# A change to a kernel

A Trainium2 kernel in raw Bass. Each change is traced through the code before it is run; then its result is given, and at the end why.

## The inputs

From the reference program:

~~~python
D_MODEL = 2048
BATCH = 1
SEQ = 256
DEPTH = 2
D_MIX = D_MODEL
ATTN_WIDTH = D_MIX // 2
ATTN_HEAD_DIM = 128
ATTN_HEADS = ATTN_WIDTH // ATTN_HEAD_DIM
ROPE_DIM = ATTN_HEAD_DIM // 4
ROPE_THETA = 500000.0
MOBA_BLOCK = 256
MOBA_TOPK = 3
Q_CHUNK = 16
SSD_WIDTH = D_MIX - ATTN_WIDTH
SSD_HEAD_DIM = 64
SSD_HEADS = SSD_WIDTH // SSD_HEAD_DIM
SSD_GROUPS = 2
SSD_STATE = 128
SSD_CONV = 4
SSD_CHUNK = 128
CONV_DIM = SSD_WIDTH + 2 * SSD_GROUPS * SSD_STATE
IN_DIM = 3 * ATTN_WIDTH + SSD_WIDTH + CONV_DIM + SSD_HEADS
D_FF = 4 * D_MODEL
NORM_EPS = 1e-6
kernel_name = "hymba_moba_ssd_sandwich_trunk"
_drawn_inputs = setup_inputs
def setup_inputs(seed: int = 0) -> dict:
    key = jax.random.key(seed)
    ks = jax.random.split(key, 18)
    f32 = jnp.float32
    def normal(k, shape, scale):
        return jax.random.normal(k, shape, f32) * scale
    def gain(k, shape):
        return 1.0 + 0.05 * jax.random.normal(k, shape, f32)
    x = jax.random.normal(ks[0], (BATCH, SEQ, D_MODEL), f32)
    offset = jax.random.randint(ks[1], (BATCH, 1), 0, 4096, dtype=jnp.int32)
    positions = offset + jnp.arange(SEQ, dtype=jnp.int32)[None, :]
    dt_init = jnp.exp(jax.random.uniform(ks[9], (DEPTH, SSD_HEADS), f32,
                                         math.log(1e-3), math.log(1e-1)))
    dt_bias = dt_init + jnp.log(-jnp.expm1(-dt_init))
    a_log = jnp.log(jax.random.uniform(ks[10], (DEPTH, SSD_HEADS), f32, 1.0, 16.0))
    return {
        "x": x,
        "positions": positions,
        "pre_mix_norm": gain(ks[2], (DEPTH, D_MODEL)),
        "post_mix_norm": gain(ks[3], (DEPTH, D_MODEL)),
        "pre_mlp_norm": gain(ks[4], (DEPTH, D_MODEL)),
        "post_mlp_norm": gain(ks[5], (DEPTH, D_MODEL)),
        "w_in": normal(ks[6], (DEPTH, D_MODEL, IN_DIM), D_MODEL ** -0.5),
        "conv_w": normal(ks[7], (DEPTH, SSD_CONV, CONV_DIM), SSD_CONV ** -0.5),
        "conv_b": normal(ks[8], (DEPTH, CONV_DIM), 0.01),
        "dt_bias": dt_bias,
        "a_log": a_log,
        "d_skip": gain(ks[11], (DEPTH, SSD_HEADS)),
        "attn_out_norm": gain(ks[12], (DEPTH, ATTN_WIDTH)),
        "ssd_out_norm": gain(ks[13], (DEPTH, SSD_WIDTH)),
        "w_out": normal(ks[14], (DEPTH, D_MIX, D_MODEL), D_MIX ** -0.5),
        "w_up": normal(ks[15], (DEPTH, D_MODEL, D_FF), D_MODEL ** -0.5),
        "w_down": normal(ks[16], (DEPTH, D_FF, D_MODEL), D_FF ** -0.5),
    }
def setup_inputs(seed=0):
    import zlib
    import numpy as np
    out = dict(_drawn_inputs(seed))
    spreads = {}
    factors = {'conv_b': 6.096}
    for name, (base, spread) in spreads.items():
        noise = np.random.default_rng([zlib.crc32(name.encode()), seed]).standard_normal(out[name].shape)
        drawn = base * np.exp(spread * noise) if base else spread * noise
        out[name] = __import__('jax').numpy.asarray(drawn.astype(out[name].dtype))
    for name, factor in factors.items():
        out[name] = (out[name] * factor).astype(out[name].dtype)
    return out
~~~

## The kernel

This version passes the check below. Parts that the changes do not touch are left out, as marked.

~~~python
from contextlib import ExitStack
import numpy as np
import concourse.bass as bass
from concourse import mybir
ALU = mybir.AluOpType
ACT = mybir.ActivationFunctionType
AX = mybir.AxisListType
F32 = mybir.dt.float32
F32R = mybir.dt.float32r
I32 = mybir.dt.int32
BF16 = mybir.dt.bfloat16
P = 128
DEPTH, D, SEQ, DFF = 2, 2048, 256, 8192
TT = SEQ // P
KT = D // P
HEADS, DH, ROPE, THETA = 8, 128, 32, 500000.0
HALF = ROPE // 2
AW = HEADS * DH
SH, SP_, SG, SN, TAPS = 16, 64, 2, 128, 4
SW = SH * SP_
CONV = SW + 2 * SG * SN
EPS = 1e-6
NEG = -3e38
RING = 4
CK = 2
# ... lines 26 to 31 stand in the diff
QB = DFF // QUARTERS // CB
NB = B_MLP + QUARTERS * 2 * QB
MIX_SLOTS = B_MLP * NC
COL_Q, COL_K, COL_V, COL_Z, COL_XBC = 0, AW, 2 * AW, 3 * AW, 3 * AW + SW
COL_DT = COL_XBC + CONV
NCT = CONV // P
G_MIX, G_MLP, G_ATTN, G_SSD = 0, KT, 2 * KT, 2 * KT + AW // P
G_TAP = G_SSD + SW // P
G_BIAS = G_TAP + TAPS * NCT
NPRM = G_BIAS + NCT
# ... lines 42 to 59 left out
AD_SSDT = [87, 89, 94, 95]
ATTNT_BANK, SSDT_BANK = [0, 1, 3, 0], [2, 2, 2, 3]
X_SUM, X_MS, X_INV, X_EPS, Y_SUM, Y_MS, Y_INV, A_MS, A_INV, S0_MS, S0_INV, S1_MS, S1_INV = range(13)
NST = 13
# ... lines 64 to 70 stand in the diff
def is_first(q, i):
    return type(q) is int and type(i) is int and q == 0 and i == 0
def leaves(b):
    return NC * (b + 1) + AHEAD - 1
def trunk(nc, x, positions, pre_mix_norm, post_mix_norm, pre_mlp_norm, post_mlp_norm, w_in, conv_w,
          conv_b, dt_bias, a_log, d_skip, attn_out_norm, ssd_out_norm, w_out, w_up, w_down, out):
    ctx = ExitStack()
    with ctx:
        def sb(name, shape, dt=F32):
            return ctx.enter_context(nc.sbuf_tensor(name, shape, dt))
# ... lines 81 to 84 left out
        a_hi = sb("a_hi", [P, KT, SEQ], F32R)
        a_lo = sb("a_lo", [P, KT, SEQ], F32R)
        u_hi = sb("u_hi", [P, KT, SEQ], F32R)
        u_lo = sb("u_lo", [P, KT, SEQ], F32R)
        ybuf = sb("ybuf", [P, TT * D])
        xbcT = sb("xbcT", [P, NCT, SEQ])
        x_tok = sb("x_tok", [P, TT, SW])
        v_tok = sb("v_tok", [P, TT, AW])
        zg = sb("zg", [P, D])
        b_tok = sb("b_tok", [P, SG, SN])
# ... lines 95 to 102 stand in the diff
        cmask = sb("cmask", [P, P], BF16)
        ident_b = sb("ident_b", [P, P], BF16)
        ones = sb("ones", [P, P])
        cosT = sb("cosT", [ROPE, SEQ])
        sinT = sb("sinT", [ROPE, SEQ])
# ... lines 108 to 110 left out
        row = sb("row", [P, 3, SH])
        row_all = sb("row_all", [P, DEPTH + 1, 3, SH])
        minus_half = sb("minus_half", [P, 2])
        freq = sb("freq", [ROPE, 2])
        sq = sb("sq", [P, TT, 4])
        ysq = sb("ysq", [P, TT, 4])
        st = sb("st", [P, NST, TT])
        dts = sb("dts", [P, 8, TT, SH])
        adt_hi = sb("adt_hi", [P, TT, SH], F32R)
        adt_lo = sb("adt_lo", [P, TT, SH], F32R)
        decay = sb("decay", [P, 2, SH])
        mx = sb("mx", [P, 4])
# ... lines 123 to 127 left out
        M = [ctx.enter_context(nc.psum_tensor(f"M{i}", [P, CB], F32)) for i in range(4)]
        qk = ybuf[:, :].rearrange("p (h s) -> p h s", s=SEQ)
        attn = ybuf[:, 0:TT * AW].rearrange("p (h t d) -> p h t d", t=TT, d=DH)
        y = ybuf[:, :].rearrange("p (t n) -> p t n", t=TT)
# ... lines 132 to 147 stand in the diff
        junk = cbm[:, :, :].rearrange("p a n -> p (a n)")
        up_banks = 2 * QB * QUARTERS
        per = dict(
            hi_ready=NB * NC,
            split_done=NB * NC,
            mm_done=NB * NC,
            x_ready=16,
# ... lines 155 to 157 left out
            prm_ready=1, wdt_landed=16, wdt_hi_ready=1, wdt_ready=1,
# ... lines 159 to 162 left out
            sega_hi=8, sega_ready=8, seg_mm=8, sege_ready=8, segm_ready=8, yd_mm=8, yoff_mm=2,
            y_added=4, yoff_mul=2, yoff_added=2,
            rope_swapped=8, rope_mul=8, rope_cos=8, rope_ready=8,
            score_mm=4, nmax_ready=4, probs_ready=4, pt_mm=4, pt_a=4, pt_v=4, pv_mm=4, attn_out=4,
# ... lines 167 to 173 stand in the diff
            dve_chain=DVE_LINKS,
        )
        sem = {n: ctx.enter_context(nc.semaphore(n)) for n in per}
        raw_landed = [ctx.enter_context(nc.semaphore(f"raw_landed{s}")) for s in range(RING)]
        acc_free = [ctx.enter_context(nc.semaphore(f"acc_free{i}")) for i in range(2)]
        names = ["const_step", "const_ready", "ident_ready", "prm_landed", "out_norms_landed", "row_landed", "row_ready", "pos_landed",
# ... lines 180 to 182 left out
        once = {n: ctx.enter_context(nc.semaphore(n)) for n in names}
        def upto(name, l, n):
            return sem[name], l * per[name] + n
        def chunk(b, c):
            return b * NC + c
# ... lines 188 to 191 left out
        def heads8(a, t, g):
            return a[:, t, g * CB:(g + 1) * CB].rearrange("p (h n) -> p h n", h=SH // SG)
        def per_head(a, g):
            n = SH // SG
# ... lines 196 to 199 left out
        def load_x(engine, c):
            engine.dma_start(x_sb[:, :, c * CB:(c + 1) * CB],
                             x[0, :, c * CB:(c + 1) * CB].rearrange("(t p) n -> p t n", p=P))\
                .then_inc(x_landed[c], 16)
        def load_parameters(engine, landed, r0, n, a):
            engine.dma_start(probs[r0:r0 + n, 0:DEPTH * P].rearrange("r (l n) -> r l n", n=P),
                             a.rearrange("l (r n) -> r l n", n=P)).then_inc(once[landed], 16)
        @block.sync
        def _(sp):
            def load(b, c, src):
                sp.wait_ge(sem["split_done"], chunk(b, c) + 1)
                sp.dma_start(raw[:, c % RING].rearrange("p (k n) -> p k n", k=CK),
                             src.rearrange("(k p) n -> p k n", p=P)).then_inc(raw_landed[c % RING], 16)
# ... lines 213 to 219 stand in the diff
                        load_block(l * NB + b0 + i, w_in, l, 0, i * CB + c0)
                with sp.Fori(0, B_MLP - B_OUT) as i:
                    load_block(l * NB + B_OUT + i, w_out, l, 0, i * CB)
                with sp.Fori(0, QUARTERS) as q:
                    with sp.Fori(0, QB) as i:
                        load_block(l * NB + q * (2 * QB) + i + B_MLP, w_up, l, 0, q * (QB * CB) + i * CB)
                    with sp.Fori(0, QB) as i:
                        load_block(l * NB + q * (2 * QB) + i + (B_MLP + QB), w_down, l, q * (QB * CB), i * CB)
            for c in range(AHEAD):
                load(DEPTH * NB, c, w_in[0, c * CK * P:(c + 1) * CK * P, COL_XBC:COL_XBC + CB])
            for c in range(4):
                sp.wait_ge(*upto("x_ready", DEPTH, 2 * (c + 1)))
                for t in range(TT):
                    sp.dma_start(out[0, t * P:(t + 1) * P, c * CB:(c + 1) * CB],
                                 x_sb[:, t, c * CB:(c + 1) * CB]).then_inc(once["out_landed"], 16)
            for s in range(RING):
                sp.wait_ge(raw_landed[s], 16 * (2 * DEPTH * NB + (1 if s < AHEAD else 0)))
            sp.wait_ge(once["out_landed"], 16 * 4 * TT)
        @block.gpsimd
        def _(pool):
            step, ready = once["const_step"], once["const_ready"]
            pool.memset(ident[:], 0.0).then_inc(step, 1)
# ... lines 242 to 245 left out
            pool.affine_select(out=ident[:], in_=ident[:], compare_op=ALU.not_equal, fill=1.0, base=0,
                               pattern=[[-1, P]], channel_multiplier=1).then_inc(once["ident_ready"], 1)
            load_parameters(pool, "out_norms_landed", G_ATTN, AW // P, attn_out_norm)
            load_parameters(pool, "out_norms_landed", G_SSD, SW // P, ssd_out_norm)
# ... lines 250 to 256 stand in the diff
            pool.memset(wdt_w, 0.0).then_inc(step, 1)
            pool.memset(ones[:], 1.0).then_inc(ready, 1)
            pool.memset(convr[:, :, :, 0:TAPS - 1], 0.0).then_inc(ready, 1)
            pool.wait_ge(step, 5)
            pool.affine_select(out=tri[:], in_=tri[:], compare_op=ALU.is_ge, fill=0.0, base=0,
                               pattern=[[1, P]], channel_multiplier=-1).then_inc(ready, 1)
            pool.affine_select(out=low_w, in_=low_w, compare_op=ALU.is_gt, fill=0.0, base=0,
# ... lines 264 to 269 stand in the diff
                pool.dma_start(row_all[:, 0:DEPTH, i], a.partition_broadcast(P)).then_inc(once["row_landed"], 16)
            pool.wait_ge(step, 7)
# ... lines 272 to 279 stand in the diff
            pool.tensor_scalar(cosT[:], tab_turn, -2.0, 1.0, ALU.mult, ALU.add).then_inc(once["table_ready"], 1)
            pool.memset(row_all[:, DEPTH], 0.0).then_inc(once["row_ready"], 1)
            pool.wait_ge(once["row_landed"], 16 * 3)
            pool.tensor_copy(row[:], row_all[:, 0]).then_inc(once["row_ready"], 1)
            pool.wait_ge(once["row_ready"], 2)
            with pool.Fori(0, DEPTH) as l:
                def power(name, n, k_out, k_in, waited, w_n):
# ... lines 287 to 293 stand in the diff
                for i in range(TT * SG):
                    t, g = divmod(i, SG)
                    pool.tensor_tensor(heads8(ys, t, g), heads8(x_tok, t, g), per_head(row[:, 2], g),
# ... lines 297 to 306 left out
                def rope_cos(r):
                    pool.wait_ge(*upto("rope_swapped", l, r + 1))
                    pool.wait_ge(once["table_ready"], 1)
                    pool.tensor_tensor(qk[0:ROPE, 2 * r:2 * r + 2], qk[0:ROPE, 2 * r:2 * r + 2],
                                       cosT[:].unsqueeze(1).broadcast_to([ROPE, 2, SEQ]),
# ... lines 312 to 320 left out
                power("y", 1, Y_INV, Y_MS, "y_ms", 1).then_inc(sem["y_inv"], 1)
                pool.wait_ge(once["prm_copied"], DEPTH)
                pool.wait_ge(*upto("xT_ready", l, 16))
                pool.tensor_copy(row[:].rearrange("p i n -> p (i n)"),
                                 row_all[:].rearrange("p l i n -> p (l i n)")[:, bass.ds(l * (3 * SH) + 3 * SH, 3 * SH)])
                pool.tensor_copy(prm[:], prm_next[:].rearrange("p l n -> p (l n)")[:, bass.ds(l * NPRM, NPRM)])\
                    .then_inc(sem["prm_ready"], 1)
                power("y", 2, Y_INV, Y_MS, "y_ms", 2).then_inc(sem["y_inv"], 1)
        @block.scalar
        def _(act):
            act.dma_start(tab_pos.bitcast(I32), positions[0].partition_broadcast(ROPE))\
# ... lines 332 to 341 stand in the diff
                act.wait_ge(raw_landed[c % RING], (b * (NC // RING) + c // RING + 1) * 16)
                act.wait_ge(sem["mm_done"], chunk(b, c) + 1)
                act.activation(w_hi[:, c % RING], raw[:, c % RING], ACT.Copy).then_inc(sem["hi_ready"], 1)
            round_hi(0, 0)
            act.wait_ge(once["prm_mm"], DEPTH)
            act.activation(prm[:], M[2][:, 0:NPRM], ACT.Copy).then_inc(sem["prm_ready"], 1)
            round_hi(0, 1)
# ... lines 349 to 354 stand in the diff
                def square(in_, total, extra=0):
                    if squares[0] or extra:
                        act.wait_ge(*upto("squared", l, squares[0] + extra))
                    act.activation(junk, in_, ACT.Square, accum_out=total).then_inc(sem["squared"], 1)
                    squares[0] += 1
                def load_gain(gains):
                    act.dma_start(zg[:], gains[bass.ds(l, 1)].rearrange("a n -> (a n)").partition_broadcast(P))\
                        .then_inc(sem["gain_landed"], 16)
                def x_hi(n, j, gain):
                    act.wait_ge(*upto("xT_mm", l, 8 * n + j + 1))
                    for kk in range(2):
                        k = 2 * j + kk
                        ins = act.activation(a_hi[:, k], M[j % 4][:, kk * SEQ:(kk + 1) * SEQ], ACT.Copy,
                                             scale=prm[:, gain + k:gain + k + 1])
                    ins.then_inc(sem["xT_hi"], 1)
                def x_squares(n, c):
                    act.wait_ge(*upto("x_ready", l, 8 * n + 2 * c + 2))
# ... lines 372 to 381 left out
                def to_hi(name, n, j, bank, gain):
                    act.wait_ge(*upto(name + "_mm", l, n))
                    for kk in range(2):
                        k = 2 * j + kk
                        ins = act.activation(u_hi[:, k], M[bank][:, kk * SEQ:(kk + 1) * SEQ], ACT.Copy,
                                             scale=prm[:, gain + k:gain + k + 1])
                    ins.then_inc(sem[name + "_hi"], 1)
                act.wait_ge(*upto("prm_ready", l, 1))
                for slot in range(AHEAD, MIX_SLOTS + AHEAD):
                    b, c = divmod(slot, NC)
# ... lines 392 to 398 stand in the diff
                    if slot == AD_DT:
                        act.wait_ge(*upto("dt_abs", l, 1))
                        act.activation(dts[:, DT_EXP], dts[:, DT_ABS], ACT.Exp, scale=-1.0)\
                            .then_inc(sem["dt_exp"], 1)
                        act.activation(row[:, 1], row[:, 1], ACT.Exp).then_inc(sem["row_exp"], 1)
                    if slot == AD_DECAY:
                        act.wait_ge(*upto("decay_mm", l, 1))
                        act.activation(decay[:].rearrange("p a n -> p (a n)"), M[0][:, 0:2 * SH], ACT.Exp)\
                            .then_inc(sem["decay_ready"], 1)
                    for i in range(3):
                        if slot == leaves(i) + 3:
                            act.wait_ge(*upto("conv_step", l, 16 * (i + 1)))
                            act.activation(xbcT[:, 4 * i:4 * i + 4], xbcT[:, 4 * i:4 * i + 4], ACT.Silu)\
                                .then_inc(sem["silu_ready"], 1)
                    for i in range(TT * SG):
                        if slot == AD_XTOK + i:
                            t, g = divmod(i, SG)
                            act.wait_ge(*upto("xtok_mm", l, i + 1))
                            act.activation(x_tok[:, t, g * CB:(g + 1) * CB], M[i][:], ACT.Copy)\
                                .then_inc(sem["xtok_ready"], 1)
                    if slot == AD_CB:
                        act.wait_ge(*upto("btok_mm", l, 1))
                        act.activation(b_tok[:].rearrange("p g n -> p (g n)"), M[0][:, 0:SG * SN], ACT.Copy)\
                            .then_inc(sem["btok_ready"], 1)
                    if slot == AD_STATE:
                        act.wait_ge(*upto("state_mm", l, 1))
                        act.activation(wk[:, 2], M[0][:], ACT.Copy)
                        act.activation(wk[:, 3], M[3][:], ACT.Copy).then_inc(sem["state_ready"], 1)
# ... lines 427 to 432 left out
                    for p in range(4):
                        if slot == AD_SOFT[p]:
                            act.wait_ge(*upto("nmax_ready", l, p + 1))
                            for hh in range(2):
                                o = hh * 3 * P
                                act.activation(probs[:, o:o + 2 * P], M[0][:, hh * 2 * P:(hh + 1) * 2 * P],
                                               ACT.Exp, bias=mx[:, 2 * hh + 1:2 * hh + 2], scale=DH ** -0.5,
# ... lines 440 to 444 left out
                        if slot == AD_PT[p]:
                            act.wait_ge(*upto("pt_mm", l, p + 1))
                            act.activation(probsT[:, 0:3 * P], M[1][:, 0:3 * P], ACT.Copy).then_inc(sem["pt_a"], 1)
                    for i in range(2):
                        if slot == leaves(B_V + i):
                            act.wait_ge(*through(l, B_V + i))
                            for t in range(TT):
                                act.activation(v_tok[:, t, i * CB:(i + 1) * CB], acc[(B_V + i) % 2][t][:], ACT.Copy,
                                               scale=st[:, X_INV, t:t + 1]).then_inc(acc_free[(B_V + i) % 2], 1)
                    for g in range(SG):
                        if slot == leaves(B_Z + g):
                            act.wait_ge(*through(l, B_Z + g))
                            for t in range(TT):
                                act.activation(zs[:, t, g * CB:(g + 1) * CB], acc[(B_Z + g) % 2][t][:], ACT.Silu,
                                               scale=st[:, X_INV, t:t + 1]).then_inc(acc_free[(B_Z + g) % 2], 1)
# ... lines 460 to 483 left out
                def up_pair(q, i):
                    for j in range(2):
# ... lines 486 to 498 left out
                        for k in range(2):
                            n = q * (2 * QB) + i * 4 + (2 * j + k)
                            act.wait_ge(*upto("u_sq", l, n + 1))
                            act.activation(wk[:, k], acc[1 - j][k][:], ACT.Relu).then_inc(acc_free[1 - j], 1)
# ... lines 503 to 531 left out
        def _(pe):
            pe.wait_ge(once["ident_ready"], 1)
            pe.wait_ge(once["prm_landed"], 16 * 4)
            pe.wait_ge(once["out_norms_landed"], 16 * 2)
            for l in range(DEPTH):
                pe.transpose(M[2 + l][:, 0:NPRM], probs[0:NPRM, l * P:(l + 1) * P], ident[0:NPRM, 0:NPRM])\
                    .then_inc(once["prm_mm"], 1)
            def take(b, c):
                pe.wait_ge(sem["split_done"], RING + 1 + chunk(b, c))
            def token_chunk(c, par, s_hi, s_lo):
                for kk in range(CK):
                    k = c * CK + kk
                    wh, wl = (w[:, c % RING, kk * CB:(kk + 1) * CB] for w in (w_hi, w_lo))
# ... lines 545 to 551 left out
            def feature_chunk(c, par, lo_ready=None):
# ... lines 553 to 556 left out
                if lo_ready:
                    for kk in range(CK):
                        k = c * CK + kk
                        for m in range(CB // P):
                            pe.matmul(o(m), w(w_hi, kk, m), a_hi[:, k], start=(k == 0 and m % 2 == 0), stop=False,
                                      skip_group_check=True)
                            pe.matmul(o(m), w(w_lo, kk, m), a_hi[:, k], start=False, stop=False,
                                      skip_group_check=True)
                    pe.wait_ge(*lo_ready)
                    for kk in range(CK):
                        for m in range(CB // P):
                            ins = pe.matmul(o(m), w(w_hi, kk, m), a_lo[:, c * CK + kk], start=False, stop=False,
# ... lines 569 to 571 left out
                for kk in range(CK):
                    k = c * CK + kk
                    for m in range(CB // P):
                        pe.matmul(o(m), w(w_hi, kk, m), a_hi[:, k], start=(k == 0 and m % 2 == 0), stop=False,
                                  skip_group_check=True)
                        pe.matmul(o(m), w(w_hi, kk, m), a_lo[:, k], start=False, stop=False, skip_group_check=True)
                        ins = pe.matmul(o(m), w(w_lo, kk, m), a_hi[:, k], start=False, stop=(k == KT - 1),
                                        skip_group_check=True)
                ins.then_inc(sem["mm_done"], 1)
            with pe.Fori(0, DEPTH) as l:
                def x_turn(n, j):
                    if j % 2 == 0:
                        pe.wait_ge(*upto("x_ready", l, 8 * n + j + 2))
                    if j >= 4:
                        pe.wait_ge(*upto("xT_ready", l, 8 * n + j - 3))
                    for kk in range(2):
                        for t in range(TT):
                            k = 2 * j + kk
                            ins = pe.transpose(M[j % 4][:, kk * SEQ + t * P:kk * SEQ + (t + 1) * P],
# ... lines 591 to 597 stand in the diff
                    ins.then_inc(sem["diag_mm"], 1)
# ... lines 599 to 608 stand in the diff
                    for t in range(TT):
                        ins = pe.transpose(M[1][:, t * P:(t + 1) * P], dtT[:, t * P:(t + 1) * P], ident[:])
                    ins.then_inc(sem["dt_turned"], 1)
                def decays():
                    pe.wait_ge(*upto("adt_ready", l, 1))
                    pe.wait_ge(*upto("inv_row_ready", l, 1))
                    pe.matmul(M[0][:, 0:SH], low[:].bitcast(F32), dts[:, A_DT, 0], start=True, stop=True)
                    pe.matmul(M[0][:, SH:2 * SH], tri[:], dts[:, A_DT, 1], start=True, stop=True)\
                        .then_inc(sem["decay_mm"], 1)
                def x_tokens(i):
# ... lines 619 to 621 left out
                    for k in range(4):
                        ins = pe.transpose(M[i][:, k * P:(k + 1) * P], xbcT[:, 4 * g + k, t * P:(t + 1) * P],
                                           ident[:])
                    ins.then_inc(sem["xtok_mm"], 1)
                def b_tokens_and_cb():
# ... lines 627 to 629 left out
                    for g in range(SG):
                        ins = pe.transpose(M[0][:, g * P:(g + 1) * P], xbcT[:, nx + g, 0:P], ident[:])
# ... lines 632 to 638 left out
                def states():
                    pe.wait_ge(*upto("btok_ready", l, 1))
                    pe.wait_ge(*upto("xdd_ready", l, 2))
                    for g in range(SG):
                        ins = pe.matmul(M[3 * g][:], b_tok[:, g], wk[:, 2 + g], start=True, stop=True)
# ... lines 644 to 690 left out
                def probs_turn(p):
# ... lines 692 to 696 left out
                    for hh in range(2):
                        for i in range(3):
                            ins = pe.transpose(M[1 + 2 * hh][:, i * P:(i + 1) * P],
                                               probs[:, (3 * hh + i) * P:(3 * hh + i + 1) * P], ident[:])
                    ins.then_inc(sem["pt_mm"], 1)
                def values(p):
# ... lines 703 to 705 left out
                    for hh in range(2):
                        h = 2 * p + hh
                        v0, v1 = (v_tok[:, t, h * DH:(h + 1) * DH] for t in range(TT))
# ... lines 709 to 715 left out
                def attn_turn(j):
# ... lines 717 to 720 left out
                    for kk in range(2):
                        for t in range(TT):
                            ins = pe.transpose(M[ATTNT_BANK[j]][:, kk * SEQ + t * P:kk * SEQ + (t + 1) * P],
                                               attn[:, 2 * j + kk, t, :], ident[:])
                    ins.then_inc(sem["attnT_mm"], 1)
                def ssd_turn(j):
# ... lines 727 to 730 left out
                        pe.wait_ge(*upto("attnT_ready", l, 3))
                    for kk in range(2):
                        for t in range(TT):
                            k = 2 * j + kk
# ... lines 735 to 740 stand in the diff
                    b, c = divmod(slot, NC)
                    if c == 0:
                        pe.wait_ge(*left(l, b, 0))
                    take(l * NB + b, c)
# ... lines 745 to 750 left out
                    elif b < B_OUT:
                        token_chunk(c, b % 2, a_hi, a_lo)
# ... lines 753 to 782 left out
                    if slot in PE_ATTNT:
                        attn_turn(PE_ATTNT.index(slot))
                def up_pair(q, i):
# ... lines 786 to 791 stand in the diff
                        for c in range(NC):
                            take(l * NB + q * (2 * QB) + i * 2 + (B_MLP + j), c)
                            hi_first = first and c == 0
# ... lines 795 to 799 left out
                def down_pair(q, i):
                    for j in range(2):
                        pe.wait_ge(*left(l, B_MLP + QB + j, 0, q * QB + i))
                        for c in range(NC):
# ... lines 804 to 816 left out
        def _(dve):
            dve.memset(mx[:], 0.0).then_inc(sem["split_done"], RING)
            dve.memset(rs[:], 0.0).then_inc(sem["u_sq"], 2)
            tstep = [0]
            def tlink(ins):
                tstep[0] += 1
                ins.then_inc(once["table_step"], 1)
                dve.wait_ge(once["table_step"], tstep[0])
            def split_lo(b, c):
                dve.wait_ge(sem["hi_ready"], chunk(b, c) + 1)
                dve.tensor_tensor(w_lo[:, c % RING], raw[:, c % RING], w_hi[:, c % RING].bitcast(F32),
                                  ALU.subtract).then_inc(sem["split_done"], 1)
# ... lines 829 to 833 left out
            dve.wait_ge(once["ident_ready"], 1)
# ... lines 835 to 837 left out
            dve.wait_ge(once["pos_landed"], 16)
# ... lines 839 to 847 left out
            dve.tensor_scalar(tab_angle, tab_angle, 3.1415925, -3.1415925, ALU.min, ALU.max)\
                .then_inc(once["table_angle"], 1)
            for c in range(AHEAD):
                split_lo(0, c)
            dve.wait_ge(sem["prm_ready"], 1)
            for l in range(DEPTH):
                dve.tensor_copy(prm_next[:, l], M[2 + (l + 1) % DEPTH][:, 0:NPRM]).then_inc(once["prm_copied"], 1)
            with dve.Fori(0, DEPTH) as l:
                links = [0]
                def link(ins):
                    links[0] += 1
                    ins.then_inc(sem["dve_chain"], 1)
                    dve.wait_ge(*upto("dve_chain", l, links[0]))
# ... lines 861 to 868 left out
                def x_mean(squares):
                    dve.wait_ge(*upto("squared", l, squares))
                    link(dve.tensor_reduce(st[:, X_SUM], sq[:], AX.X, ALU.add))
                    dve.tensor_scalar(st[:, X_MS], st[:, X_SUM], 1.0 / D, EPS, ALU.mult, ALU.add)\
                        .then_inc(sem["x_ms"], 1)
                def to_lo(name, n, j, bank, gain):
                    dve.wait_ge(*upto(name + "_hi", l, n))
                    for kk in range(2):
                        k = 2 * j + kk
                        ins = dve.scalar_tensor_tensor(u_lo[:, k], M[bank][:, kk * SEQ:(kk + 1) * SEQ],
                                                       prm[:, gain + k:gain + k + 1], u_hi[:, k].bitcast(F32),
                                                       ALU.mult, ALU.subtract)
                    ins.then_inc(sem[name + "_ready"], 1)
                def y_mean(squares):
                    dve.wait_ge(*upto("squared", l, squares))
                    link(dve.tensor_reduce(st[:, Y_SUM], ysq[:], AX.X, ALU.add))
                    if squares == SQ_Y0:
                        ins = dve.tensor_scalar(st[:, Y_MS], st[:, Y_SUM], 1.0 / D, EPS, ALU.mult, ALU.add)
                    else:
                        ins = dve.scalar_tensor_tensor(st[:, Y_MS], st[:, Y_SUM], 1.0 / D, st[:, X_EPS],
                                                       ALU.mult, ALU.add)
                    ins.then_inc(sem["y_ms"], 1)
                def update_x(n, c):
                    cols = slice(c * CB, (c + 1) * CB)
                    if c == 0:
                        dve.wait_ge(*upto("y_inv", l, n + 1))
                    for t in range(TT):
                        dve.wait_ge(*(upto("y_gained", l, 2 * c + t + 1) if n else left(l, B_OUT + c, t + 1)))
                        dve.scalar_tensor_tensor(x_sb[:, t, cols], y[:, t, cols], st[:, Y_INV, t:t + 1],
                                                 x_sb[:, t, cols], ALU.mult, ALU.add).then_inc(sem["x_ready"], 1)
# ... lines 899 to 906 left out
                    for j in NORM_BEHIND.get(slot, ()):
                        x_lo(n, j, gain)
                def dt_steps():
# ... lines 910 to 917 stand in the diff
                    link(dve.tensor_scalar(dts[:, DT_TMP], dts[:, DT_EXP], 2.0, None, ALU.add))
                    link(dve.reciprocal(dts[:, DT_TMP], dts[:, DT_TMP]))
                    link(dve.tensor_tensor(dts[:, DT_S], dts[:, DT_EXP], dts[:, DT_TMP], ALU.mult))
                    link(dve.tensor_tensor(dts[:, DT_S2], dts[:, DT_S], dts[:, DT_S], ALU.mult))
                    link(dve.tensor_scalar(dts[:, DT], dts[:, DT_S2], 1.0 / 17, None, ALU.mult))
                    for k in (15, 13, 11, 9, 7, 5, 3):
                        link(dve.scalar_tensor_tensor(dts[:, DT], dts[:, DT], 1.0 / k, dts[:, DT_S2],
                                                      ALU.add, ALU.mult))
                    link(dve.scalar_tensor_tensor(dts[:, DT], dts[:, DT], 1.0, dts[:, DT_S], ALU.add, ALU.mult))
                    link(dve.tensor_scalar(dts[:, DT_TMP], dts[:, DT_IN], 0.0, None, ALU.max))
                    link(dve.scalar_tensor_tensor(dts[:, DT], dts[:, DT], 2.0, dts[:, DT_TMP], ALU.mult, ALU.add))
                    dve.wait_ge(*upto("row_exp", l, 1))
                    link(dve.scalar_tensor_tensor(dts[:, A_DT], dts[:, DT], -1.0,
                                                  row[:, 1].unsqueeze(1).broadcast_to([P, TT, SH]),
                                                  ALU.mult, ALU.mult))
                    dve.tensor_copy(adt_hi[:], dts[:, A_DT]).then_inc(sem["adt_hi_ready"], 1)
                    dve.wait_ge(*upto("adt_hi_ready", l, 1))
                    dve.tensor_tensor(adt_lo[:], dts[:, A_DT], adt_hi[:].bitcast(F32), ALU.subtract)\
                        .then_inc(sem["adt_ready"], 1)
                def conv(b, k):
                    n0 = 16 * b + 8 * k
                    dve.wait_ge(*left(l, b, k + 1))
                    for tap in range(TAPS - 1, -1, -1):
                        for m in range(2):
                            ct = 4 * b + 2 * k + m
                            n = n0 + 2 * (TAPS - 1 - tap) + m
                            src = convr[:, k, m, tap:tap + SEQ]
                            wt = prm[:, G_TAP + tap * NCT + ct:G_TAP + tap * NCT + ct + 1]
                            if tap == TAPS - 1:
                                ins = dve.tensor_scalar(xbcT[:, ct], src, wt, prm[:, G_BIAS + ct:G_BIAS + ct + 1],
                                                        ALU.mult, ALU.add)
                            else:
                                dve.wait_ge(*upto("conv_step", l, n - 1))
                                ins = dve.scalar_tensor_tensor(xbcT[:, ct], src, wt, xbcT[:, ct],
                                                               ALU.mult, ALU.add)
# ... lines 953 to 957 left out
                for slot in range(AHEAD, MIX_SLOTS + AHEAD):
                    b, c = divmod(slot, NC)
# ... lines 960 to 967 left out
                    if slot == AD_DIAG:
                        dve.wait_ge(*upto("x_inv", l, 1))
                        for t in range(TT):
# ... lines 971 to 977 stand in the diff
                            dve.wait_ge(*through(l, i))
                            dve.wait_ge(*upto("inv_row_ready", l, 1))
                            for k in range(2):
                                r = (i - B_Q) * 2 + k
                                dst = convr[:, k, :, TAPS - 1:] if i < B_Q else qk[:, 2 * r:2 * r + 2]
# ... lines 983 to 991 left out
                    if slot == AD_XDT:
                        for i in range(TT * SG):
                            t, g = divmod(i, SG)
                            dve.wait_ge(*upto("skip_done", l, i + 1))
                            dve.tensor_tensor(heads8(x_tok, t, g), heads8(x_tok, t, g), per_head(dts[:, DT, t], g),
                                              ALU.mult).then_inc(sem["xdt_ready"], 1)
                    if slot == AD_XDT + 1:
                        dve.wait_ge(*upto("xdt_ready", l, 4))
                        dve.wait_ge(*upto("decay_ready", l, 1))
                        for g in range(SG):
                            dve.tensor_tensor(wk[:, 2 + g].rearrange("p (h n) -> p h n", n=SP_),
                                              heads8(x_tok, 0, g), per_head(decay[:, 0], g), ALU.mult)\
# ... lines 1004 to 1014 left out
                    for j in range(4):
                        if slot == AD_Y[j]:
# ... lines 1017 to 1019 left out
                            dve.tensor_tensor(ysg, ysg, M[3 * g][:], ALU.add).then_inc(sem["y_added"], 1)
                            if t:
# ... lines 1022 to 1027 left out
                                dve.tensor_tensor(ysg, ysg, wk[:, 2 + g], ALU.add).then_inc(sem["yoff_added"], 1)
                    for r in range(8):
# ... lines 1030 to 1037 left out
                        if slot == AD_ROPE[r] + 1:
# ... lines 1039 to 1041 left out
                            dve.tensor_tensor(rot, rot, rope_t, ALU.add).then_inc(sem["rope_ready"], 1)
# ... lines 1043 to 1069 left out
                    for g in range(SG):
# ... lines 1071 to 1078 left out
                        if slot == leaves(B_Z + g) + 1:
                            dve.wait_ge(*upto("squared", l, SQ_S1 if g else SQ_S0))
                            dve.tensor_scalar(st[:, ms], ssq[:, 1 + g], 1.0 / CB, EPS, ALU.mult, ALU.add)\
                                .then_inc(sem["ssd_ms"], 1)
                        if slot == leaves(B_Z + g) + 2:
                            dve.wait_ge(*upto("ssd_inv", l, g + 1))
                            for t in range(TT):
                                ysg = ys[:, t, g * CB:(g + 1) * CB]
                                ins = dve.tensor_scalar(ysg, ysg, st[:, inv, t:t + 1], None, ALU.mult)
                            ins.then_inc(sem["ssd_ready"], 1)
                    for i in range(4):
                        if slot == leaves(B_OUT + i):
                            if i == 0:
                                dve.wait_ge(*upto("gain_landed", l, 16))
# ... lines 1093 to 1104 left out
                def up_pair(q, i):
                    for j in range(2):
                        b = l * NB + q * (2 * QB) + i * 2 + (B_MLP + j)
                        first = j == 0 and is_first(q, i)
                        for c in range(AHEAD, NC + AHEAD):
                            split = (lambda: split_lo(b, c)) if c < NC else (lambda: split_lo(b + 1, c - NC))
                            if first:
# ... lines 1112 to 1125 stand in the diff
                            dve.tensor_tensor(wk[:, 2 + k], wk[:, k], wk[:, k], ALU.mult)\
                                .then_inc(sem["u_sq"], 1)
                            dve.wait_ge(*upto("u_sq", l, n + 3))
                            dve.wait_ge(*upto("u_hi_ready", l, n + 1))
                            k0 = i * 8 + (4 * j + 2 * k)
                            uh, ul = (a[:, k0:k0 + 2] if type(i) is int else a[:, bass.ds(k0, 2)]
                                      for a in (u_hi, u_lo))
                            dve.tensor_tensor(ul.rearrange("p k s -> p (k s)"), wk[:, 2 + k],
                                              uh.rearrange("p k s -> p (k s)").bitcast(F32),
                                              ALU.subtract).then_inc(sem["u_ready"], 1)
                def down_pair(q, i):
                    for j in range(2):
                        b = l * NB + q * (2 * QB) + i * 2 + (B_MLP + QB + j)
                        for c in range(AHEAD, NC):
                            split_lo(b, c)
                        for c in range(AHEAD):
                            split_lo(b + 1, c)
                        dve.wait_ge(sem["mm_done"], RING + chunk(b + 1, 0))
# ... lines 1144 to 1150 stand in the diff
                            dve.tensor_tensor(yp, yp, acc[1 - j][t][:], ALU.add).then_inc(acc_free[1 - j], 1)
                        if last:
                            if n == 0:
                                dve.wait_ge(*upto("gain_landed", l, 32))
                            for t in range(TT):
# ... lines 1156 to 1159 left out
                                dve.tensor_tensor(yp, yp, zg[:, n * CB:(n + 1) * CB], ALU.mult)\
                                    .then_inc(sem["y_gained"], 1)
# ... lines 1162 to 1172 left out
                assert links[0] == DVE_LINKS, links[0]
_INS = ["x", "positions", "pre_mix_norm", "post_mix_norm", "pre_mlp_norm", "post_mlp_norm", "w_in", "conv_w",
        "conv_b", "dt_bias", "a_log", "d_skip", "attn_out_norm", "ssd_out_norm", "w_out", "w_up", "w_down"]
# ... lines 1176 to 1188 left out
~~~

## The check

Each version is built for the chip and then run in the instruction-level simulator with its race detector on. The run must end, and the outputs must be finite and agree with the reference within bounds. A version can fail by a data race, a semaphore race, a deadlock, NaN or inf, wrong values, a read of memory that it has not written, or a refusal by the build. The simulator fills memory that was never written with NaN and refuses most reads of bytes that still belong to an earlier tile.

## Change 1, to the kernel above

~~~diff
--- before.py
+++ after.py
@@ -26,6 +26,7 @@
 CB = 512
 NC = KT // CK
 W = CK * CB
+WARM = 12
 AHEAD = 3
 B_XBC, B_Q, B_K, B_V, B_Z, B_OUT, B_MLP = 0, 3, 5, 7, 9, 11, 15
 QUARTERS = 4
@@ -64,7 +65,7 @@
 DT_IN, DT_ABS, DT_EXP, DT_TMP, DT_S, DT_S2, DT, A_DT = range(8)
 SQ_X0, SQ_S0, SQ_A, SQ_S1, SQ_Y0, SQ_X1 = 8, 10, 12, 14, 22, 30
 SQ_Y1 = SQ_X1 + TT * QB
-DVE_LINKS = 36
+DVE_LINKS = 38
 NORM_PE = {0: (2, 3), 1: (4,), 2: (5,), 3: (6,), 4: (7,)}
 NORM_BEFORE = {AHEAD: (0, 1), AHEAD + 1: (2, 3)}
 NORM_BEHIND = {AHEAD + 2: (4,), AHEAD + 3: (5,), AHEAD + 4: (6,), AHEAD + 5: (7,)}
@@ -95,8 +96,7 @@
         convr = sb("convr", [P, 2, 2, TAPS - 1 + SEQ])
         wk = sb("wk", [P, 4, CB])
         cbm = sb("cbm", [P, TT * SG, P])
-        wdt_hi = sb("wdt_hi", [P, KT * SH + P - SH], F32R)
-        wdt_lo = sb("wdt_lo", [P, KT * SH + P - SH], F32R)
+        wdt_both = sb("wdt_both", [P, 2 * KT * SH + P - 2 * SH], F32R)
         ident = sb("ident", [P, P])
         tri = sb("tri", [P, P])
         low = sb("low", [P, P], F32R)
@@ -132,16 +132,18 @@
         ys = xbcT[:, 0:SW // P, :].rearrange("p a s -> p (a s)").rearrange("p (t n) -> p t n", t=TT)
         zs = zg[:, :].rearrange("p (t n) -> p t n", t=TT)
         rope_t = convr[0:ROPE, 0, :, TAPS - 1:]
-        wdt = wk[:, 3, 0:KT * SH]
+        wdt = wk[:, 3, 0:KT * SH].rearrange("p (k n) -> p k n", n=SH)
         dtT = wk[:, 0, 0:SEQ]
+        wdt_parts = wdt_both[:, 0:2 * KT * SH].rearrange("p (k a n) -> p k a n", a=2, n=SH)
+        wdt_hi, wdt_lo = wdt_parts[:, :, 0], wdt_parts[:, :, 1]
         tab = x_tok[0:ROPE, :, :].rearrange("p t n -> p (t n)")
         tab_f, tab_m = tab[:, 0:HALF], tab[:, HALF:ROPE]
         tab_pos, tab_angle, tab_turn, tab_sin = (tab[:, i * SEQ:(i + 1) * SEQ] for i in range(1, 5))
         seg_hi = [u_hi[:, 2 * i:2 * i + 2].rearrange("p k s -> p (k s)") for i in range(2)]
         seg_lo = [u_lo[:, 2 * i:2 * i + 2].rearrange("p k s -> p (k s)") for i in range(2)]
         seg_e = wk[:, 1]
-        tab_first = x_tok[0:ROPE, 1, 2 * CB - 4:2 * CB]
-        low_w, cmask_w, wdt_w = v_tok[:, 0, 0:P], v_tok[:, 0, P:2 * P], v_tok[:, 0, 2 * P:3 * P - SH]
+        tab_first, tab_last = x_tok[0:ROPE, 1, 2 * CB - 4:2 * CB], x_tok[0:ROPE, 1, 2 * CB - 8:2 * CB - 4]
+        low_w, cmask_w, wdt_w = v_tok[:, 0, 0:P], v_tok[:, 0, P:2 * P], v_tok[:, 0, 2 * P:3 * P - 2 * SH]
         probs = wk[:, 0:2].rearrange("p a n -> p (a n)")
         probsT = wk[:, 2:4].rearrange("p a n -> p (a n)")
         diag = wk[:, 1, 0:SEQ].rearrange("p (t n) -> p t n", t=TT)
@@ -167,7 +169,7 @@
             attn_ms=1, attn_inv=1, attn_ready=1, attnT_mm=4, attnT_hi=4, attnT_ready=4,
             gated=2, ssd_ms=2, ssd_inv=2, ssd_ready=2, ssdT_mm=4, ssdT_hi=4, ssdT_ready=4,
             squared=SQ_Y1,
-            gain_landed=32, y_ms=2, y_inv=2, y_gained=8, y_zero=1,
+            gain_landed=32, y_ms=2, y_inv=2, y_gained=8, y_zero=4,
             u_hi_ready=up_banks,
             u_sq=up_banks,
             u_ready=up_banks,
@@ -213,7 +215,8 @@
             def load_block(b, w, l, r0, c0):
                 for c in range(NC):
                     load(b, c, w[l, bass.ds(r0 + c * CK * P, CK * P), bass.ds(c0, CB)])
-            load_x(sp, 0)
+            load_parameters(sp, "prm_landed", G_TAP, TAPS * NCT, conv_w.rearrange("l k n -> l (k n)"))
+            load_parameters(sp, "prm_landed", G_BIAS, NCT, conv_b)
             with sp.Fori(0, DEPTH) as l:
                 for b0, n, c0 in ((B_XBC, B_Q - B_XBC, COL_XBC), (B_Q, B_OUT - B_Q, COL_Q)):
                     with sp.Fori(0, n) as i:
@@ -250,7 +253,6 @@
             def relay_x(c):
                 pool.wait_ge(x_landed[c], 16)
                 pool.memset(rinv[:, c:c + 1], 0.0).then_inc(sem["x_ready"], 2)
-            relay_x(0)
             pool.memset(tri[:], 1.0).then_inc(step, 1)
             pool.memset(low_w, 1.0).then_inc(step, 1)
             pool.memset(cmask_w, 0.0).then_inc(step, 1)
@@ -264,6 +266,10 @@
                                pattern=[[-1, P]], channel_multiplier=1).then_inc(step, 1)
             pool.affine_select(out=cmask_w, in_=cmask_w, compare_op=ALU.is_ge, fill=NEG, base=0,
                                pattern=[[-1, P]], channel_multiplier=1).then_inc(step, 1)
+            load_x(pool, 1)
+            relay_x(0)
+            for c in range(2, 4):
+                load_x(pool, c)
             for c in range(1, 4):
                 relay_x(c)
             for i, a in enumerate((dt_bias, a_log, d_skip)):
@@ -272,8 +278,7 @@
             pool.tensor_copy(ident_b[:], ident[:]).then_inc(ready, 1)
             pool.tensor_copy(low[:], low_w).then_inc(ready, 1)
             pool.tensor_copy(cmask[:], cmask_w).then_inc(ready, 1)
-            pool.tensor_copy(wdt_hi[:, KT * SH:], wdt_w).then_inc(ready, 1)
-            pool.tensor_copy(wdt_lo[:, KT * SH:], wdt_w).then_inc(ready, 1)
+            pool.tensor_copy(wdt_both[:, 2 * KT * SH:], wdt_w).then_inc(ready, 1)
             pool.wait_ge(once["table_sin"], 2)
             pool.tensor_tensor(tab_turn, tab_sin, tab_sin, ALU.mult).then_inc(step, 1)
             pool.wait_ge(step, 8)
@@ -287,7 +292,7 @@
                     pool.wait_ge(*upto(waited, l, w_n))
                     return pool.tensor_tensor(st[:, k_out], st[:, k_in], minus_half[:], ALU.pow)
                 pool.wait_ge(sem["mm_done"], RING + chunk(l * NB, 0))
-                pool.dma_start(wdt.rearrange("p (k n) -> p k n", n=SH), w_in[bass.ds(l, 1), :, COL_DT:COL_DT + SH]
+                pool.dma_start(wdt, w_in[bass.ds(l, 1), :, COL_DT:COL_DT + SH]
                                .rearrange("a (k p) n -> p (a k) n", p=P)).then_inc(sem["wdt_landed"], 16)
                 power("x_inv", 1, X_INV, X_MS, "x_ms", 1).then_inc(sem["x_inv"], 1)
                 pool.wait_ge(*upto("xtok_ready", l, 4))
@@ -332,10 +337,7 @@
                 .then_inc(once["pos_landed"], 16)
             load_parameters(act, "prm_landed", G_MIX, KT, pre_mix_norm)
             load_parameters(act, "prm_landed", G_MLP, KT, pre_mlp_norm)
-            load_parameters(act, "prm_landed", G_TAP, TAPS * NCT, conv_w.rearrange("l k n -> l (k n)"))
-            load_parameters(act, "prm_landed", G_BIAS, NCT, conv_b)
-            for c in range(1, 4):
-                load_x(act, c)
+            load_x(act, 0)
             act.wait_ge(sem["split_done"], RING)
             act.activation(tab_first, mx[0:ROPE, :], ACT.Sin).then_inc(once["table_sin"], 1)
             def round_hi(b, c):
@@ -349,6 +351,7 @@
             act.wait_ge(once["table_angle"], 1)
             act.activation(sinT[:], tab_angle, ACT.Sin, scale=freq[:, 1:2])
             act.activation(tab_sin, tab_angle, ACT.Sin, scale=0.5).then_inc(once["table_sin"], 1)
+            act.activation(tab_last, mx[0:ROPE, :], ACT.Silu)
             round_hi(0, 2)
             with act.Fori(0, DEPTH) as l:
                 squares = [0]
@@ -392,7 +395,7 @@
                     norm_turn(0, slot, G_MIX, lambda: round_hi(l * NB + b, c))
                     if slot == AD_DIAG:
                         act.wait_ge(*upto("wdt_landed", l, 16))
-                        act.activation(wdt_hi[:, 0:KT * SH], wdt, ACT.Copy).then_inc(sem["wdt_hi_ready"], 1)
+                        act.activation(wdt_hi, wdt, ACT.Copy).then_inc(sem["wdt_hi_ready"], 1)
                     if slot == leaves(0):
                         act.wait_ge(*upto("diag_mm", l, 1))
                         act.activation(inv_row[:], M[0][:, 0:SEQ], ACT.Copy).then_inc(sem["inv_row_ready"], 1)
@@ -591,7 +594,7 @@
                                                x_sb[:, t, k * P:(k + 1) * P], ident[:])
                     ins.then_inc(sem["xT_mm"], 1)
                 def inv_row_and_dt():
-                    pe.wait_ge(once["const_ready"], 8)
+                    pe.wait_ge(once["const_ready"], 7)
                     pe.wait_ge(*upto("diag_ready", l, 1))
                     for t in range(TT):
                         ins = pe.matmul(M[0][:, t * P:(t + 1) * P], ones[:], diag[:, t], start=True, stop=True)
@@ -599,10 +602,9 @@
                     pe.wait_ge(*upto("wdt_ready", l, 1))
                     o = M[1][:, 0:SEQ]
                     for k in range(KT):
-                        wh, wl = (w[:, k * SH:k * SH + P] for w in (wdt_hi, wdt_lo))
-                        pe.matmul(o, wh, a_hi[:, k], start=(k == 0), stop=False)
-                        pe.matmul(o, wh, a_lo[:, k], start=False, stop=False)
-                        ins = pe.matmul(o, wl, a_hi[:, k], start=False, stop=(k == KT - 1))
+                        w = wdt_both[:, k * 2 * SH:k * 2 * SH + P]
+                        pe.matmul(o, w, a_hi[:, k], start=(k == 0), stop=False)
+                        ins = pe.matmul(o, w, a_lo[:, k], start=False, stop=(k == KT - 1))
                     ins.then_inc(sem["dt_mm"], 1)
                 def dt_turn():
                     pe.wait_ge(*upto("dtT_ready", l, 1))
@@ -735,6 +737,10 @@
                             ins = pe.transpose(M[SSDT_BANK[j]][:, kk * SEQ + t * P:kk * SEQ + (t + 1) * P],
                                                ys[:, t, k * P:(k + 1) * P], ident[:])
                     ins.then_inc(sem["ssdT_mm"], 1)
+                def stay_warm():
+                    for _ in range(WARM):
+                        pe.matmul(M[0][:, 0:P], ident[:], ident[:], start=True, stop=True)
+                stay_warm()
                 x_turn(0, 0)
                 x_turn(0, 1)
                 for slot in range(MIX_SLOTS):
@@ -786,6 +792,7 @@
                     for j in range(2):
                         first = j == 0 and is_first(q, i)
                         if first:
+                            stay_warm()
                             x_turn(1, 0)
                             x_turn(1, 1)
                         pe.wait_ge(*left(l, B_MLP + j, 0, q * QB + i))
@@ -910,8 +917,11 @@
                     dve.wait_ge(*upto("dt_turned", l, 1))
                     dve.wait_ge(*upto("x_inv", l, 1))
                     for t in range(TT):
-                        link(dve.scalar_tensor_tensor(dts[:, DT_IN, t], M[1][:, t * P:t * P + SH],
-                                                      st[:, X_INV, t:t + 1], row[:, 0], ALU.mult, ALU.add))
+                        for part in range(2):
+                            src = M[1][:, t * P + part * SH:t * P + (part + 1) * SH]
+                            link(dve.scalar_tensor_tensor(dts[:, DT_IN, t], src, st[:, X_INV, t:t + 1],
+                                                          dts[:, DT_IN, t] if part else row[:, 0],
+                                                          ALU.mult, ALU.add))
                     dve.scalar_tensor_tensor(dts[:, DT_ABS], dts[:, DT_IN], -1.0, dts[:, DT_IN], ALU.mult, ALU.max)\
                         .then_inc(sem["dt_abs"], 1)
                     dve.wait_ge(*upto("dt_exp", l, 1))
@@ -971,7 +981,7 @@
                             ins = dve.tensor_scalar(diag[:, t], ident[:], st[:, X_INV, t:t + 1], None, ALU.mult)
                         ins.then_inc(sem["diag_ready"], 1)
                         dve.wait_ge(*upto("wdt_hi_ready", l, 1))
-                        dve.tensor_tensor(wdt_lo[:, 0:KT * SH], wdt, wdt_hi[:, 0:KT * SH].bitcast(F32), ALU.subtract)\
+                        dve.tensor_tensor(wdt_lo, wdt, wdt_hi.bitcast(F32), ALU.subtract)\
                             .then_inc(sem["wdt_ready"], 1)
                     for i in range(B_V):
                         if slot == leaves(i):
@@ -1112,14 +1122,16 @@
                                 norm_turn(1, c, G_MLP, split)
                             else:
                                 split()
+                            if j == 1 and is_first(q, i) and c >= NC - 1:
+                                dve.wait_ge(*upto("x_ready", l, 16))
+                                n = c - (NC - 1)
+                                dve.memset(ybuf[:, n * 2 * CB:(n + 1) * 2 * CB], 0.0).then_inc(sem["y_zero"], 1)
                         if first:
                             dve.wait_ge(*upto("squared", l, SQ_X1))
                             link(dve.tensor_reduce(st[:, X_SUM], sq[:], AX.X, ALU.add))
                             link(dve.tensor_scalar(st[:, X_MS], st[:, X_SUM], 1.0 / D, EPS, ALU.mult, ALU.add))
                             link(dve.scalar_tensor_tensor(st[:, X_EPS], st[:, X_MS], EPS, st[:, X_MS],
                                                           ALU.mult, ALU.mult))
-                            dve.wait_ge(*upto("x_ready", l, 16))
-                            dve.memset(ybuf[:], 0.0).then_inc(sem["y_zero"], 1)
                         for k in range(2):
                             n = q * (2 * QB) + i * 4 + (2 * j + k)
                             dve.wait_ge(*left(l, B_MLP + j, k + 1, q * QB + i))
@@ -1144,7 +1156,7 @@
                         last = type(q) is int
                         n = 2 * i + j
                         if not last:
-                            dve.wait_ge(*upto("y_zero", l, 1))
+                            dve.wait_ge(*upto("y_zero", l, 4))
                         for t in range(TT):
                             yp = y[:, t, n * CB:(n + 1) * CB] if last else \
                                 y[:, t, bass.ds(i * (2 * CB) + j * CB, CB)]
~~~

### Trace

1. Hunks in order.
- `WARM = 12`; `DVE_LINKS` goes 36 to 38.
- `wdt_hi`/`wdt_lo` buffers become one `wdt_both`, with views `wdt_parts`, a 3-D `wdt`, a 96-wide `wdt_w`, and `tab_last`.
- `y_zero` goes from 1 to 4 per layer.
- SP issues the conv_w and conv_b loads in place of x column 0; ACT loads x 0; Pool loads x 1, 2, 3 and relays 0 later.
- Pool has one `wdt_both` tail copy instead of two; the `const_ready` wait goes 8 to 7.
- ACT gets a `Silu` into `tab_last` and writes the strided `wdt_hi`.
- PE runs two dt matmuls per k, and `stay_warm` on M[0] in two places.
- DVE: two-part `DT_IN`, strided `wdt_lo`, `ybuf` memset in four pieces.

2. Shapes of `wdt_both`. Width is 2·16·16 + 128 − 32 = 608 floats; the old pair held 2·368 = 736, so space falls. The tail `wdt_both[:, 512:]` has 96 columns and `wdt_w` is `v_tok[:, 0, 256:352]`, also 96. The PE slice is `wdt_both[:, k * 2 * SH:k * 2 * SH + P]`: k=0 reads 0..127, k=7 reads 224..351, k=15 reads 480..607. The last ends exactly at the edge.

3. Who writes those bytes before PE reads them? ACT fills `wdt_parts[:, :, 0]` (step 32, 16 wide) after `wdt_landed`. DVE fills `[:, :, 1]` after `wdt_hi_ready` and raises `wdt_ready`, for which PE waits. Pool's tail copy raises `const_ready`. The printed increments are ones, convr, tri, ident_b, low, cmask and the tail: seven, against the former eight. PE's `wait_ge(once["const_ready"], 7)` is therefore the full count. A wait for 8 in an omitted line cannot be judged; no printed one remains. In layer 1, the `wdt` DMA follows a Pool wait on `mm_done` for the first chunk of that layer, behind all layer-0 dt matmuls in PE order, so the rewrite is ordered.

4. Is the dt arithmetic still complete? Stationary columns 0..15 are hi of k and 16..31 are lo of k; later columns only make unused finite rows. Output rows 0..15 collect hi·(a_hi + a_lo), rows 16..31 lo·(a_hi + a_lo). After `dt_turn`, DVE reads `M[1][:, t * P + part * SH:...]`: columns 0..15 and 16..31 for t=0, 128..143 and 144..159 for t=1. Part 0 gives M·inv + row; part 1 adds M·inv to `dts[:, DT_IN, t]`. The sum equals the old three products plus the tiny lo·lo. Part 1 reads part 0's result, and `link` makes DVE wait for each. `link` calls rise from 2 to 4, so 36 + 2 = 38 satisfies the assertion. One PSUM input per instruction keeps within the limit the Trainium skill sets for VectorE on its PSUM page. The dtT copy is left out, but `dt_turn` already transposes all 128 rows of it.

5. Operands of the split: `wdt` is [128,16,16], `wdt_hi` the same, and `wdt_hi.bitcast(F32)` keeps element size. Dim 0 still steps partitions and the rest step within the row. Both parts are written as F32R. Legal.

6. Start-up loads. `prm_landed` gets two increments of 16 from ACT and two from SP; PE waits for `16 * 4`, the total, so no partial sum can satisfy it. Each `x_landed[c]` has exactly one DMA. Pool issues x 1, then waits for x 0, which ACT issues before any ACT wait, then issues 2 and 3 before their relays. Does the later `relay_x(0)` form a cycle? The Pool instructions ahead of it wait only on Pool's own `step`, as far as printed, and SP's loads wait on `split_done`. No cycle. The relays remain in order 0..3, so `x_ready` 2, 4, 6, 8 keep their meaning. The parameter loads write `probs` rows, which no printed start-up line otherwise writes.

7. `tab_last` is flat columns 2040..2043 of `x_tok`; the tables reach 5·256 = 1280, and `tab_first` is 2044..2047. It reads `mx`, which DVE memset before `split_done` RING, and ACT has waited for that. Could it conflict with the later `x_tok` copy? Both are ACT writes, the queue is strict FIFO by the Trainium skill's TensorE page, and `round_hi(0, 2)` directly behind raises `hi_ready`, on which DVE, then PE, then ACT's `xtok_mm` wait depend. The later DVE writes of `mx` lie behind that same signal. Closed.

8. `stay_warm` at the top of a layer writes M[0][:, 0:128] without waiting. Layer 0: earlier PE work used M[2] and M[3], and `ident_ready` has been waited for. Layer 1: the last reader of M[0] was the layer-0 MLP turn j=4, whose `a_hi`/`a_lo` k=8,9 feed up-projection chunk 4. PE cannot correctly run that chunk before `xT_ready` 8+5, raised after the DVE read of M[0], itself after ACT's `xT_hi`. The exact wait is in omitted lines 795 to 799 or thereabouts, but the matmul's data needs that very event. Down blocks add from `acc`, not M.

9. `stay_warm` before `x_turn(1, 0)` formerly had the `x_ready` wait ahead of any M[0] write. The last M[0] use there is `ATTNT_BANK[3] = 0`. Its ACT read makes `u_hi` and its DVE read makes `u_lo` for k=6,7, signalled by `attnT_ready` 4; the B_OUT chunks consume those bytes earlier on PE. So the event PE needs for the data also releases the bank. The `ssdT` turns use banks 2 and 3. Does the following transpose conflict? It is PE after PE into one bank; PSUM writes land in issue order by the PSUM page, and every warm matmul is its own `start=True, stop=True` group. No value of it is read.

10. `ybuf` memset. In `up_pair(0, 0)` with j=1, c runs 3..10; c >= 7 gives n = 0, 1, 2, 3, covering 0..1023 through 3072..4095: all 4096 columns, four increments. Is `x_ready` 16 reachable? It comes from relays or the previous layer (8) and `update_x(0, c)` (4·2), and was formerly waited for even earlier, at the end of j=0. `update_x` also follows the ACT squares via `y_inv`, so old y readers are finished. `n` is reassigned in the `for k` loop before use. Down pairs wait `upto("y_zero", l, 4)`: 4, then 8, against 4 and 8 increments. Between the old and new place only up-projection work stands on DVE, none of it on `ybuf`.

11. Weighing. The riskiest new access is the unguarded M[0] write in `stay_warm` ahead of `x_turn(1, 0)`; the dependence of B_OUT's matmuls on `u_lo` k=6,7 closes it, with the literal wait out of sight. Next is a possible omitted wait on `const_ready` 8. All printed counts, shapes and orders agree, so a pass is forecast.

Verdict before the run: it passes the check (chance of passing: 87 in 100).

### Result

The version passed the check.

## Why change 1 passed

A near version failed with a data race:

~~~text
PsumBankConflict: PSUM bank conflict (core 0): DVE READ(M3) and the earlier PE WRITE(M3) both use PSUM bank 7, partitions 0-31, and nothing orders them: the earlier instruction is PE instruction #14 and engine DVE is only synchronized with PE instructions through #2.
Prior Instruction I-3044 :  PE Matmult out=[dt.float32@M3_set:[[512, 128], [1, 128]]] in=[dt.float32@ident_set:[[128, 128], [1, 128]], dt.float32@ident_set:[[128, 128], [1, 128]]] start_tensor_calc=True stop_tensor_calc=True tile_size=(128, 128) tile_position=(0, 0) 
[cut]
~~~

From that version to this one:

~~~diff
--- before.py
+++ after.py
@@ -740,5 +740,5 @@
                 def stay_warm():
                     for _ in range(WARM):
-                        pe.matmul(M[3][:, 0:P], ident[:], ident[:], start=True, stop=True)
+                        pe.matmul(M[0][:, 0:P], ident[:], ident[:], start=True, stop=True)
                 stay_warm()
                 x_turn(0, 0)
~~~

The easiest break is the first `stay_warm()`, which opens a layer with no wait of its own. At that point in layer 0 the two set-up transposes have put the parameters of layers 0 and 1 into `M[2]` and `M[3]`. DVE reads both banks in `dve.tensor_copy(prm_next[:, l], M[2 + (l + 1) % DEPTH][:, 0:NPRM])`, taking M[3] first. PE waits for no signal from that copy before the warm matmuls.

The line that keeps this right is `pe.matmul(M[0][:, 0:P], ident[:], ident[:], start=True, stop=True)`: no printed set-up line has a reader pending on M[0].

The near version differs only in writing M[3] there. Its message names a DVE read of M3 against PE instruction #14, with DVE synchronized only through #2. Two transposes plus `WARM = 12` matmuls make 14, so #2 is the last transpose and #14 the last warm matmul. The reading instruction is cut off; it is likely the `prm_next` copy.

The deciding rule comes from the message: two engines used one PSUM bank with nothing ordering them. The PSUM page of the Trainium skill agrees that TensorE and VectorE must be kept apart by bank and quadrant. On a chip the near version could also copy identity values in place of parameters (not run).

The trace in hindsight. The forecast was right. Step 8 decided it: "Layer 0: earlier PE work used M[2] and M[3]". It leaves out the DVE copy still reading those banks, which is what makes M[0] the safe choice, and step 11 ranked the second `stay_warm` site as riskier.

Step 3 is false in "a Pool wait on `mm_done` for the first chunk of that layer". `RING + chunk(l * NB, 0)` is 4 + 376 = 380 in layer 1, and with the count starting at `RING` it is met once the 376 chunks of layer 0 are done. Its conclusion stands.

Steps 3, 8 and 9 rested partly on left-out lines. The pass settles, for the simulator, the `const_ready` count of 7 and the order of both M[0] writes.

To carry over. When dummy matmuls are added to keep the PE array busy, check for their PSUM bank which other engine may still have a read pending there, set-up copies before the loop included.
